# A change to a kernel

A Trainium2 kernel in Tile. Each change is traced through the code before it is run; then its result is given, and at the end why.

## The inputs

From the reference program:

~~~python
D_MODEL = 2048
BATCH = 1
SEQ = 256
DEPTH = 2
N_A_LAYERS = DEPTH // 2
N_B_LAYERS = DEPTH - N_A_LAYERS
GM_WIDTH = 2 * D_MODEL
GM_GROUPS = 16
GM_GROUP_DIM = GM_WIDTH // GM_GROUPS
CHUNK = 128
N_HEADS = 16
QK_NOPE_DIM = 128
QK_ROPE_DIM = 64
V_HEAD_DIM = 128
Q_LORA_RANK = 512
KV_LORA_RANK = 512
ATTN_WIDTH = N_HEADS * V_HEAD_DIM
ROPE_THETA = 10000.0
Q_BLOCK = 128
EPS = 1e-6
kernel_name = "yoco_gmlp_mla_adaln_trunk"
_drawn_inputs = setup_inputs
def setup_inputs(seed: int = 0) -> dict:
    key = jax.random.key(seed)
    ks = iter(jax.random.split(key, 32))
    D = D_MODEL
    def nrm(shape, std):
        return std * jax.random.normal(next(ks), shape, jnp.float32)
    return {
        "x": nrm((BATCH, SEQ, D), 1.0),
        "c": nrm((BATCH, D), 1.0),
        "ada_w": nrm((DEPTH, D, 3 * D), 0.5 * D ** -0.5),
        "ada_b": nrm((DEPTH, 3 * D), 0.02),
        "norm_g": 1.0 + nrm((DEPTH, D), 0.02),
        "a_w_in": nrm((N_A_LAYERS, D, 3 * GM_WIDTH), D ** -0.5),
        "a_ln_g": 1.0 + nrm((N_A_LAYERS, GM_WIDTH), 0.02),
        "a_ln_b": nrm((N_A_LAYERS, GM_WIDTH), 0.02),
        "a_w_s": nrm((N_A_LAYERS, GM_GROUPS, CHUNK, CHUNK), CHUNK ** -0.5),
        "a_b_s": 1.0 + nrm((N_A_LAYERS, GM_GROUPS, CHUNK), 0.1),
        "a_w_out": nrm((N_A_LAYERS, GM_WIDTH, D), GM_WIDTH ** -0.5),
        "kv_ada_w": nrm((D, 2 * D), 0.5 * D ** -0.5),
        "kv_ada_b": nrm((2 * D,), 0.02),
        "kv_norm_g": 1.0 + nrm((D,), 0.02),
        "kv_w_dkv": nrm((D, KV_LORA_RANK + QK_ROPE_DIM), D ** -0.5),
        "kv_g_kva": 1.0 + nrm((KV_LORA_RANK,), 0.02),
        "kv_w_ukv": nrm((KV_LORA_RANK, N_HEADS * (QK_NOPE_DIM + V_HEAD_DIM)), KV_LORA_RANK ** -0.5),
        "kv_g_kn": 1.0 + nrm((QK_NOPE_DIM,), 0.02),
        "kv_g_kr": 1.0 + nrm((QK_ROPE_DIM,), 0.02),
        "b_w_in": nrm((N_B_LAYERS, D, Q_LORA_RANK + ATTN_WIDTH), D ** -0.5),
        "b_g_qa": 1.0 + nrm((N_B_LAYERS, Q_LORA_RANK), 0.02),
        "b_w_uq": nrm((N_B_LAYERS, Q_LORA_RANK, N_HEADS * (QK_NOPE_DIM + QK_ROPE_DIM)), Q_LORA_RANK ** -0.5),
        "b_g_qn": 1.0 + nrm((N_B_LAYERS, QK_NOPE_DIM), 0.02),
        "b_g_qr": 1.0 + nrm((N_B_LAYERS, QK_ROPE_DIM), 0.02),
        "b_w_out": nrm((N_B_LAYERS, ATTN_WIDTH, D), ATTN_WIDTH ** -0.5),
    }
def setup_inputs(seed=0):
    import zlib
    import numpy as np
    out = dict(_drawn_inputs(seed))
    spreads = {}
    factors = {'ada_b': 3.776,
     'norm_g': 8.0,
     'a_ln_g': 8.0,
     'a_ln_b': 8.0,
     'a_b_s': 3.811,
     'kv_ada_b': 8.0,
     'kv_norm_g': 8.0,
     'kv_g_kva': 22.108,
     'kv_g_kn': 24.571,
     'kv_g_kr': 31.771,
     'b_g_qa': 8.0,
     'b_g_qn': 26.149,
     'b_g_qr': 34.051}
    for name, (base, spread) in spreads.items():
        noise = np.random.default_rng([zlib.crc32(name.encode()), seed]).standard_normal(out[name].shape)
        drawn = base * np.exp(spread * noise) if base else spread * noise
        out[name] = __import__('jax').numpy.asarray(drawn.astype(out[name].dtype))
    for name, factor in factors.items():
        out[name] = (out[name] * factor).astype(out[name].dtype)
    return out
~~~

## The kernel

This version passes the check below.

~~~python
from collections import deque
from contextlib import ExitStack, nullcontext
import concourse.bass as bass
import concourse.tile as tile
from concourse import mybir
from concourse._compat import with_exitstack
from concourse.masks import make_identity
F32 = mybir.dt.float32
F32R = mybir.dt.float32r
AF = mybir.ActivationFunctionType
ALU = mybir.AluOpType
AX = mybir.AxisListType
PSUM = bass.MemoryType.PSUM
P = 128
D = 2048
S = 256
NT = S // P
GW = 2 * D
GROUPS = 16
DN = 128
DR = 64
DV = 128
R = 512
EPS = 1e-6
KD = D // P
NB = 1024
NEG = -3.0e38
VEC_COLS = ["norm_g0", "norm_g1", "kv_norm_g", "kva", "qa", "gqn", "gkn", "bs", "bsh0", "bsc0", "bga0", "bsh1", "bsc1", "bga1", "bshk", "bsck"]
VEC_W = [KD, KD, KD, R // P, R // P, 1, 1, GROUPS] + 8 * [KD]
DQ = DN + DR
SCALE = float(DQ) ** -0.5
STAGES = (1, 1, 2, 2, 2)
TAIL = 1
AQ = 0.8
BQ = 0.7
EARLY = 4
MM = 4
BANKS = ({"mb": 2, "aux": 2}, {"mb": 1, "aux": 3}, {"tr": 1, "aux": 3})
SCRATCH = {"a": 4, "b": 4, "pair": 4, "h": 2, "sq": 2, "rm": 2}
LEAD = 2
STOP = 12
START = 3
CQ = 1.0
FQ = 0.5
QLEAD = 1
class Banks:
    def __init__(self, tc):
        self.tc, self.phase, self.ctx = tc, -1, ExitStack()
        self.mm = self.ctx.enter_context(tc.tile_pool(name="psm", bufs=MM, space=PSUM))
        self.sub = ExitStack()
        self.next()
    def next(self):
        self.sub.close()
        self.phase += 1
        self.n = -1
        self.split = BANKS[self.phase]
        self.pool = self.sub.enter_context(self.tc.tile_pool(name=f"ps{self.phase}", bufs=1, space=PSUM))
    def close(self):
        self.sub.close()
        self.ctx.close()
    def tile(self, tag, name):
        if tag == "mm":
            self.n += 1
            if self.n % (MM + self.split.get("mb", 0)) < MM:
                return self.mm.tile([P, 512], F32, tag=tag, name=name)
            tag = "mb"
        tag = tag if tag in self.split else "aux"
        return self.pool.tile([P, 512], F32, tag=tag, name=name, bufs=self.split[tag])
@with_exitstack
def trunk_kernel(ctx: ExitStack, tc: tile.TileContext, a: dict, out: bass.AP):
    nc = tc.nc
    ctx.enter_context(tc.manual_schedule(engines={nc.sync.engine}))
    const = ctx.enter_context(tc.tile_pool(name="const", bufs=1))
    big = ctx.enter_context(tc.tile_pool(name="big", bufs=13))
    wraw = ctx.enter_context(tc.tile_pool(name="wraw", bufs=4))
    wsp = ctx.enter_context(tc.tile_pool(name="wsp", bufs=4))
    tmp = ctx.enter_context(tc.tile_pool(name="tmp", bufs=2))
    sml = ctx.enter_context(tc.tile_pool(name="sml", bufs=4))
    banks = Banks(tc)
    ctx.callback(banks.close)
    def slot(name, dtype=F32):
        return big.tile([P, 2048], dtype, tag="big", name=name)
    def scratch(shape, name, tag="a", dtype=F32):
        return tmp.tile(shape, dtype, tag=tag, name=name, bufs=SCRATCH[tag])
    def bank(name, tag="aux"):
        return banks.tile(tag, name)
    crow = slot("crow")
    nc.sync.dma_start(crow[0:1, :], a["c"])
    xt = []
    for t in range(NT):
        x_sb = slot(f"x{t}")
        nc.sync.dma_start(x_sb, a["x"][t * P:(t + 1) * P, :])
        xt.append(x_sb)
    vec = const.tile([P, sum(VEC_W)], F32, name="vec")
    nc.sync.dma_start(vec, a["vecs"])
    col, o = {}, 0
    for n, w in zip(VEC_COLS, VEC_W):
        col[n] = vec[:, o:o + w]
        o += w
    s_b = slot("s_b")
    nc.scalar.activation(crow[0:1, :], crow[0:1, :], AF.Silu)
    nc.gpsimd.partition_broadcast(s_b, crow[0:1, :])
    ident = const.tile([P, P], F32, name="ident")
    make_identity(nc, ident)
    ones = const.tile([P, P], F32, name="ones")
    nc.vector.memset(ones, 1.0)
    nhalf = const.tile([P, 4], F32, name="nhalf")
    nc.vector.memset(nhalf, -0.5)
    def rstd_of(ms, n, scale=1.0):
        t = sml.tile([P, 4], F32, tag="rs0", name="rs0")
        r = sml.tile([P, 4], F32, tag="rs1", name="rs1")
        nc.vector.tensor_scalar(out=t[:, :n], in0=ms, scalar1=scale, scalar2=EPS, op0=ALU.mult, op1=ALU.add)
        nc.gpsimd.tensor_tensor(out=r[:, :n], in0=t[:, :n], in1=nhalf[:, :n], op=ALU.pow)
        return r[:, :n]
    def squares(dst, src, tag="sq"):
        j = scratch([P, src.shape[-1]], "sq", tag)
        nc.scalar.activation(j, src, AF.Square, accum_out=dst)
    def rms_rstd(pieces):
        n = len(pieces)
        ss = sml.tile([P, 4], F32, tag="ss4", name="ss4")
        for i, p in enumerate(pieces):
            squares(ss[:, i:i + 1], p, "a")
        return rstd_sum(ss, n, sum(p.shape[-1] for p in pieces))
    def rstd_sum(ss, n, width):
        if n > 1:
            sq = sml.tile([P, 1], F32, tag="ss1", name="ss1")
            nc.vector.tensor_reduce(out=sq, in_=ss[:, :n], axis=AX.X, op=ALU.add)
        else:
            sq = ss[:, 0:1]
        return rstd_of(sq, 1, 1.0 / width)
    def split(src, hi, lo):
        nc.scalar.copy(hi, src)
        nc.vector.tensor_tensor(out=lo, in0=src, in1=hi.bitcast(F32), op=ALU.subtract)
    hold = [None]
    class Ada:
        def __init__(self, name, w, c0):
            self.w, self.c0, self.k, self.name = w, c0, 0, name
            self.col = const.tile([P, KD], F32, name="col_" + name)
        def step(self):
            k, n = self.k, self.name
            r0 = self.c0 + k * P
            t = wraw.tile([P, D], F32, tag="raw", name="araw")
            nc.sync.dma_start(t, self.w[r0:r0 + P, :])
            o = self.col[:, k:k + 1]
            with tc.issue_after(hold[0].ins) if hold[0] else nullcontext():
                nc.vector.tensor_tensor_reduce(out=t, in0=t, in1=s_b, scale=1.0, scalar=col["b" + n][:, k:k + 1], op0=ALU.mult, op1=ALU.add, accum_out=o)
            if n.startswith("sc"):
                g = col[{"sc0": "norm_g0", "sc1": "norm_g1", "sck": "kv_norm_g"}[n]][:, k:k + 1]
                nc.vector.scalar_tensor_tensor(out=o, in0=o, scalar=1.0, in1=g, op0=ALU.add, op1=ALU.mult)
            self.k += 1
    ada_w, kvw = a["ada_wT"], a["kv_ada_wT"]
    ada = {
        "sh0": Ada("sh0", ada_w[0], 0), "sc0": Ada("sc0", ada_w[0], D), "ga0": Ada("ga0", ada_w[0], 2 * D),
        "sh1": Ada("sh1", ada_w[1], 0), "sc1": Ada("sc1", ada_w[1], D), "ga1": Ada("ga1", ada_w[1], 2 * D),
        "shk": Ada("shk", kvw, 0), "sck": Ada("sck", kvw, D),
    }
    background = [n for k in range(KD) for n in ("ga0",)] + [n for k in range(KD) for n in ("sh1", "sc1")] + \
                 [n for k in range(KD) for n in ("shk", "sck")] + [n for k in range(KD) for n in ("ga1",)]
    quota = [0.0]
    def bg(amount):
        quota[0] += amount
        while quota[0] >= 1.0 and background:
            quota[0] -= 1.0
            ada[background.pop(0)].step()
    def bg_until(left):
        while len(background) > left:
            ada[background.pop(0)].step()
    def gate_rows(n):
        g = slot("gate")
        for i in range(4):
            p = bank("px")
            for j in range(4):
                d = scratch([P, P], "diag", "rm")
                k = i * 4 + j
                nc.scalar.activation(d, ident, AF.Identity, scale=ada[n].col[:, k:k + 1])
                nc.tensor.matmul(p[:, j * P:(j + 1) * P], lhsT=ones, rhs=d, start=True, stop=True)
            nc.scalar.copy(g[:, i * 512:(i + 1) * 512], p)
        return g
    class Norm:
        def __init__(self, xt, name):
            self.xt = xt
            self.ts = [slot(f"{name}T{i}") for i in range(2)]
            self.st = [sml.tile([P, 4], F32, tag="st4", name="st4") for _ in range(NT)]
            self.rb = const.tile([P, S], F32, name=name + "rb")
        def chunk(self, t, q):
            src = self.xt[t][:, q * 512:(q + 1) * 512]
            squares(self.st[t][:, q:q + 1], src, "a")
            p = bank("px")
            for j in range(4):
                nc.tensor.transpose(p[:, j * P:(j + 1) * P], src[:, j * P:(j + 1) * P], ident)
            dst = self.ts[q // 2].rearrange("p (k t) -> p k t", t=S)[:, (q % 2) * 4:(q % 2) * 4 + 4, t * P:(t + 1) * P]
            nc.scalar.copy(dst, p.rearrange("p (k t) -> p k t", t=P))
        def finish(self, t):
            r = rstd_sum(self.st[t], 4, D)
            d = scratch([P, P], "diag", "rm")
            nc.vector.tensor_scalar_mul(d, ident, r)
            p = bank("px")
            nc.tensor.matmul(p[:, :P], lhsT=ones, rhs=d, start=True, stop=True)
            nc.scalar.copy(self.rb[:, t * P:(t + 1) * P], p[:, :P])
        def h(self, n, k, hi, lo, t0=0, t1=S):
            src = self.ts[k // 8][:, (k % 8) * S + t0:(k % 8) * S + t1]
            h = scratch([P, S], "h", "h")[:, :t1 - t0]
            b = ada["sh" + n].col[:, k:k + 1]
            nc.vector.scalar_tensor_tensor(out=h, in0=src, scalar=ada["sc" + n].col[:, k:k + 1], in1=self.rb[:, t0:t1], op0=ALU.mult, op1=ALU.mult)
            nc.scalar.activation(hi, h, AF.Identity, bias=b)
            return nc.vector.scalar_tensor_tensor(out=lo, in0=h, scalar=b, in1=hi.bitcast(F32), op0=ALU.add, op1=ALU.subtract)
    def small_pair():
        return [scratch([P, 2, S], g, "pair", F32R) for g in ("shi", "slo")]
    class H:
        def __init__(self, name):
            self.s = [[slot(f"{name}{'hl'[w]}{i}", F32R) for i in range(2)] for w in range(2)]
        def at(self, w, k):
            return self.s[w][k // 8][:, (k % 8) * S:(k % 8 + 1) * S]
        def lhs(self, kk):
            return lambda c, w: self.at(w, 2 * kk + c)
    def load_split(w, kk, n, nk=2):
        raw = wraw.tile([P, nk, n], F32, tag="raw", name="raw")
        nc.sync.dma_start(raw, w[kk * nk * P:(kk + 1) * nk * P, :].rearrange("(c p) n -> p c n", p=P))
        per = max(1, NB // n) if n < NB else 1
        parts = []
        for c0 in range(0, nk, per):
            hi = wsp.tile([P, per, n], F32R, tag="hi", name="hi")
            lo = wsp.tile([P, per, n], F32R, tag="lo", name="lo")
            split(raw[:, c0:c0 + per, :], hi, lo)
            parts += [(hi[:, c, :], lo[:, c, :]) for c in range(per)]
        return parts
    def mms(ps, t, lh, wt, widths, first, last):
        for c, (hi, lo) in enumerate(wt):
            for which, rhss in ((0, (hi, lo)), (1, (hi,))):
                lt = lh(c, which)[:, t * P:(t + 1) * P]
                for rhs in rhss:
                    off = 0
                    for i, wd in enumerate(widths):
                        nc.tensor.matmul(ps[i][:, :wd], lhsT=lt, rhs=rhs[:, off:off + wd],
                                         start=(first and c == 0 and which == 0 and rhs is hi),
                                         stop=(last and c == len(wt) - 1 and which == 1))
                        off += wd
    later = deque()
    def drive(items):
        items = iter(items)
        nxt = next(items, None)
        ready = nxt[0]() if nxt else None
        while nxt:
            cur, got = nxt, ready
            nxt = next(items, None)
            late = len(cur) > 3
            if nxt and not late:
                ready = nxt[0]()
            cur[1](got)
            if nxt and late:
                ready = nxt[0]()
            cur[2]()
            if later:
                later.popleft()()
    class Block:
        def __init__(self, lhs, w, nkk, widths, evac):
            self.lhs, self.w, self.nkk, self.widths, self.evac = lhs, w, nkk, widths, evac
            self.n = sum(widths)
            self.ps = None
            self.first = None
        def prepare(self, kk):
            return lambda: (load_split(self.w, kk, self.n), self.lhs(kk))
        def compute(self, kk, last=False):
            def f(got):
                fresh = self.ps is None
                if fresh:
                    if self.first:
                        self.first()
                    self.ps = [[bank("pm", "mm") for _ in self.widths] for _ in range(NT)]
                for t in range(NT):
                    mms(self.ps[t], t, got[1], got[0], self.widths, fresh, last or kk == self.nkk - 1)
            return f
        def close(self, evac=None, t=None):
            for t_ in range(NT) if t is None else (t,):
                for i, wd in enumerate(self.widths):
                    (evac or self.evac)(t_, i, self.ps[t_][i][:, :wd])
            if t is None:
                self.ps = None
        def items(self, quota=0.0, tail=0, after=None, before=None, then=None, start=0, stop=99):
            n = self.nkk - tail
            for kk in range(n):
                def post(kk=kk):
                    if kk == self.nkk - 1:
                        self.close()
                    if start <= kk < stop:
                        bg(quota)
                yield self.prepare(kk), self.compute(kk), post
            if tail:
                kks = range(n, self.nkk)
                def prep():
                    got = [self.prepare(kk)() for kk in kks]
                    if before:
                        before()
                    return got
                def comp(got):
                    for t in range(NT):
                        for j, kk in enumerate(kks):
                            mms(self.ps[t], t, got[j][1], got[j][0], self.widths, False, kk == self.nkk - 1)
                        self.close(t=t)
                        if after:
                            after(t)
                def post():
                    if then:
                        then()
                    bg(quota * tail if n < stop else 0.0)
                yield (prep, comp, post, "late") if then else (prep, comp, post)
    norm0 = Norm(xt, "x")
    for t in range(NT):
        for q in range(4):
            norm0.chunk(t, q)
        norm0.finish(t)
    h0 = H("h")
    w_in = a["a_w_in"]
    vt = [slot(f"v{i}").rearrange("p (t n) -> p t n", t=NT) for i in range(4)]
    sz = [None] * 4
    ut = slot("u0").rearrange("p (t n) -> p t n", t=NT)
    vst = const.tile([P, NT, 8, 6], F32, name="vst")
    def piece(tl, t, n):
        return tl[:, t, n * 512:(n + 1) * 512]
    def ev_v(i, t, n, ps):
        dst = piece(vt[i], t, n)
        nc.scalar.activation(dst, ps, AF.Gelu_apprx_tanh)
        nc.vector.bn_stats(vst[:, t, i * 2 + n, :], dst)
    def ev_z(i, t, n, ps):
        nc.scalar.activation(piece(sz[i], t, n), ps, AF.Silu)
    def uz(i, t, n, ps):
        u = scratch([P, 512], "ug")
        nc.scalar.activation(u, ps, AF.Gelu_apprx_tanh)
        y = piece(sz[i], t, n)
        nc.vector.tensor_tensor(out=y, in0=y, in1=u, op=ALU.mult)
    def in_block(which, i, evac):
        c0 = {"u": 0, "v": GW, "z": 2 * GW}[which] + i * NB
        return Block(h0.lhs, w_in[:, c0:c0 + NB], KD // 2, [512, 512], evac)
    sz[0] = slot("sz0").rearrange("p (t n) -> p t n", t=NT)
    blocks = [[in_block("v", i, None), vt[i], lambda t, n, ps, i=i: ev_v(i, t, n, ps)] for i in range(4)]
    blocks.append([in_block("z", 0, None), sz[0], lambda t, n, ps: ev_z(0, t, n, ps)])
    blocks.append([in_block("u", 0, None), ut, lambda t, n, ps: uz(0, t, n, ps)])
    def modulate(k):
        ada["sh0"].step()
        ada["sc0"].step()
        norm0.h("0", k, h0.at(0, k), h0.at(1, k))
    spilled = set()
    def spill(b, part):
        seen = b in spilled
        spilled.add(b)
        def ev(t, n, ps):
            p = piece(part, t, n)
            if seen:
                nc.vector.tensor_tensor(out=p, in0=ps, in1=p, op=ALU.add)
            else:
                nc.scalar.copy(p, ps)
        b.close(ev)
    def settle(b, part, fin):
        def ev(t, n, ps):
            p = piece(part, t, n)
            nc.vector.tensor_tensor(out=p, in0=ps, in1=p, op=ALU.add)
            fin(t, n, p)
        b.close(ev)
    def startup():
        order, kk0 = blocks if len(STAGES) % 2 else blocks[::-1], 0
        for s, width in enumerate(STAGES):
            final = s == len(STAGES) - 1
            ahead = [] if final else list(range(2 * (kk0 + width), 2 * (kk0 + width + STAGES[s + 1])))
            n, total, given = 0, width * len(order), 0
            for bi, (b, part, fin) in enumerate(order):
                stay = not final and bi == len(order) - 1
                for j in range(width):
                    n += 1
                    want = min(len(ahead), -(-len(ahead) * (n + LEAD) // total))
                    ks, given = ahead[given:want], max(given, want)
                    def post(b=b, part=part, fin=fin, end=j == width - 1, stay=stay, final=final, ks=ks):
                        if end and final:
                            settle(b, part, fin)
                        elif end and not stay:
                            spill(b, part)
                        if final:
                            bg(FQ)
                        for k in ks:
                            modulate(k)
                    yield b.prepare(kk0 + j), b.compute(kk0 + j, last=not stay and j == width - 1), post
            order = order[::-1]
            kk0 += width
    for k in range(2 * STAGES[0]):
        modulate(k)
    wsh = {}
    def spatial_weights():
        w = slot("wsT")
        nc.sync.dma_start(w, a["wsT"])
        wsh["T"] = w.rearrange("p (g t) -> p g t", t=P)
        nc.gpsimd.affine_select(out=wsh["T"], in_=wsh["T"], pattern=[[0, GROUPS], [1, P]], compare_op=ALU.is_ge, fill=0.0, base=0, channel_multiplier=-1)
        for t in range(NT):
            mv = sml.tile([P, 2], F32, tag="vmv", name="vmv")
            nc.vector.bn_aggr(mv, vst[:, t].rearrange("p a b -> p (a b)"))
            vr.append((mv, rstd_of(mv[:, 1:2], 1)))
    vr = []
    def ln_v(i, n):
        gb = []
        for w in ("a_ln_g", "a_ln_b"):
            row = scratch([1, 512], "lnrow", "b")
            c0 = i * NB + n * 512
            nc.sync.dma_start(row, a[w][:, c0:c0 + 512])
            g = scratch([P, 512], "lnb", "b")
            nc.gpsimd.partition_broadcast(g, row)
            gb.append(g)
        for t in range(NT):
            v = piece(vt[i], t, n)
            nc.vector.scalar_tensor_tensor(out=v, in0=v, scalar=vr[t][0][:, 0:1], in1=gb[0], op0=ALU.subtract, op1=ALU.mult)
            nc.vector.scalar_tensor_tensor(out=v, in0=v, scalar=vr[t][1], in1=gb[1], op0=ALU.mult, op1=ALU.add)
    yT = [None] * 4
    def mix(i, t, n):
        if yT[i] is None:
            yT[i] = slot(f"yT{i}").rearrange("p (f t) -> p f t", t=S)
        y = piece(sz[i], t, n)
        pmix = bank("pmix")
        for j in range(2):
            g = i * 4 + n * 2 + j
            nc.tensor.matmul(pmix[:, j * 256:(j + 1) * 256], lhsT=wsh["T"][:, g, :], rhs=piece(vt[i], t, n)[:, j * 256:(j + 1) * 256], start=True, stop=True)
        for j in range(2):
            g = i * 4 + n * 2 + j
            sl = slice(j * 256, (j + 1) * 256)
            nc.vector.scalar_tensor_tensor(out=y[:, sl], in0=pmix[:, sl], scalar=col["bs"][:, g:g + 1], in1=y[:, sl], op0=ALU.add, op1=ALU.mult)
        pt = bank("pt")
        for j in range(4):
            nc.tensor.transpose(pt[:, j * P:(j + 1) * P], y[:, j * P:(j + 1) * P], ident)
        nc.scalar.copy(yT[i][:, n * 4:n * 4 + 4, t * P:(t + 1) * P], pt.rearrange("p (f t) -> p f t", t=P))
    def rest_of_block(i):
        for n in range(2):
            later.append(lambda n=n: ln_v(i, n))
        for n in range(2):
            for t in range(NT):
                later.append(lambda n=n, t=t: mix(i, t, n))
    def gmlp():
        yield from startup()
        spatial_weights()
        attention_constants()
        rest_of_block(0)
        for i in range(1, 4):
            sz[i] = slot(f"sz{i}").rearrange("p (t n) -> p t n", t=NT)
            b = in_block("z", i, lambda t, n, ps, i=i: ev_z(i, t, n, ps))
            if i == 1:
                b.first = banks.next
            yield from b.items(AQ)
            yield from in_block("u", i, lambda t, n, ps, i=i: uz(i, t, n, ps)).items(AQ)
            rest_of_block(i)
        yield from project()
    def lhs_split(src2):
        def f(kk):
            hi, lo = small_pair()
            split(src2(kk), hi, lo)
            return lambda c, w: (hi, lo)[w][:, c, :]
        return f
    x1 = [slot(f"x1_{t}") for t in range(NT)]
    def residual(dst, x, c0, ps, gate):
        nc.vector.tensor_tensor(out=dst, in0=ps, in1=gate[:, c0:c0 + 512], op=ALU.mult)
        nc.vector.tensor_tensor(out=dst, in0=dst, in1=x, op=ALU.add)
    norm1 = Norm(x1, "z")
    gate0 = []
    def project():
        for i in range(2):
            xr = {}
            def ev_o(t, n, ps, i=i, xr=xr):
                c0 = i * NB + n * 512
                if not gate0:
                    gate0.append(gate_rows("ga0"))
                residual(x1[t][:, c0:c0 + 512], xr[t, n], c0, ps, gate0[0])
                norm1.chunk(t, 2 * i + n)
            def fetch(i=i, xr=xr):
                for t in range(NT):
                    for n in range(2):
                        c0 = i * NB + n * 512
                        xr[t, n] = scratch([P, 512], "xr", "b")
                        nc.sync.dma_start(xr[t, n], a["x"][t * P:(t + 1) * P, c0:c0 + 512])
            b = Block(lhs_split(lambda kk: yT[kk // 4][:, (kk % 4) * 2:(kk % 4) * 2 + 2, :]), a["a_w_out"][:, i * NB:(i + 1) * NB], GW // P // 2, [512, 512], ev_o)
            yield from b.items(AQ, tail=TAIL, after=early1 if i else None, then=late1 if i else None, before=fetch, stop=STOP if i else 99)
    at = {}
    def attention_constants():
        cs = scratch([P, NT, DR], "cs", "h")
        nc.sync.dma_start(cs, a["rope"])
        gr = scratch([P, 2, DR], "gr", "h")
        nc.sync.dma_start(gr, a["g_rope"].partition_broadcast(P))
        rc = const.tile([P, 2, NT, DR], F32, name="rc")
        rs = const.tile([P, 2, NT, DR], F32, name="rs")
        mask = const.tile([P, S], F32, name="mask")
        gqk = const.tile([P, 1], F32, name="gqk")
        nc.gpsimd.memset(mask, 0.0)
        nc.gpsimd.affine_select(out=mask[:, P:], in_=mask[:, P:], pattern=[[-1, P]], compare_op=ALU.is_ge, fill=NEG, base=0, channel_multiplier=1)
        for w in range(2):
            for t in range(NT):
                for h in range(2):
                    sl = slice(h * 32, (h + 1) * 32)
                    nc.gpsimd.tensor_tensor(out=rc[:, w, t, sl], in0=cs[:, t, 0:32], in1=gr[:, w, sl], op=ALU.mult)
                    nc.gpsimd.tensor_tensor(out=rs[:, w, t, sl], in0=cs[:, t, 32:64], in1=gr[:, w, sl], op=ALU.mult)
        nc.gpsimd.tensor_tensor(out=gqk, in0=col["gqn"], in1=col["gkn"], op=ALU.mult)
        at.update(rc=rc, rs=rs, mask=mask, gqk=gqk)
    def rope(dst, src, w, t, nh):
        c = at["rc"][:, w, t:t + 1, :].broadcast_to([P, nh, DR])
        s = at["rs"][:, w, t:t + 1, :].broadcast_to([P, nh, DR])
        m = scratch([P, nh, DR], "rm", "rm")
        nc.vector.tensor_tensor(out=m, in0=src, in1=s, op=ALU.mult)
        nc.vector.tensor_tensor(out=dst, in0=src, in1=c, op=ALU.mult)
        nc.vector.tensor_tensor(out=dst[:, :, 0:32], in0=dst[:, :, 0:32], in1=m[:, :, 32:64], op=ALU.subtract)
        nc.vector.tensor_tensor(out=dst[:, :, 32:64], in0=dst[:, :, 32:64], in1=m[:, :, 0:32], op=ALU.add)
    rinv = const.tile([P, NT, 16], F32, name="rinv")
    krT = const.tile([P, S], F32, name="krT")
    lat, szb, yb, gate1 = {}, {}, {}, {}
    w_b = a["b_w_in"]
    def early1(t):
        norm1.finish(t)
        if "h" not in at:
            at["h"] = H("g")
        h1 = at["h"]
        for k in range(EARLY):
            hold[0] = norm1.h("1", k, h1.at(0, k)[:, t * P:(t + 1) * P], h1.at(1, k)[:, t * P:(t + 1) * P], t * P, (t + 1) * P)
    def late1():
        h1 = at["h"]
        for k in range(EARLY, KD):
            norm1.h("1", k, h1.at(0, k), h1.at(1, k))
    def lhs_h1(kk):
        return lambda c, w: at["h"].at(w, 2 * kk + c)
    def latent(which, t, pieces, gname):
        r = rms_rstd(pieces)
        cn = scratch([P, R], "cn")
        o = 0
        for p in pieces:
            n = p.shape[-1]
            nc.scalar.activation(cn[:, o:o + n], p, AF.Identity, scale=r)
            o += n
        p = bank("px", "tr")
        for j in range(4):
            nc.tensor.transpose(p[:, j * P:(j + 1) * P], cn[:, j * P:(j + 1) * P], ident)
        if which not in lat:
            lat[which] = slot("lat" + which, F32R).rearrange("p (w k t) -> p w k t", w=2, t=S)
        lt = lat[which]
        h = scratch([P, 4, P], "hl")
        for j in range(4):
            nc.vector.tensor_scalar_mul(h[:, j, :], p[:, j * P:(j + 1) * P], col[gname][:, j:j + 1])
        split(h, lt[:, 0, :, t * P:(t + 1) * P], lt[:, 1, :, t * P:(t + 1) * P])
    def z_block(i):
        def ev(t, n, ps):
            if i not in szb:
                szb[i] = slot(f"szb{i}").rearrange("p (t n) -> p t n", t=NT)
            nc.scalar.activation(piece(szb[i], t, n), ps, AF.Silu)
        return Block(lhs_h1, w_b[:, R + i * NB:R + (i + 1) * NB], KD // 2, [512, 512], ev)
    def lhs_k(kk):
        while ada["sck"].k < 2 * kk + 2:
            ada[background.pop(0)].step()
        hi, lo = small_pair()
        for c in range(2):
            norm1.h("k", 2 * kk + c, hi[:, c, :], lo[:, c, :])
        return lambda c, w: (hi, lo)[w][:, c, :]
    half = {}
    def ev_dkv(t, n, ps):
        if n == 0:
            half[t] = ps
            return
        w = R - 288
        latent("kv", t, [half[t], ps[:, 0:w]], "kva")
        kr = ps[:, w:w + DR]
        r = rms_rstd([kr])
        kn = scratch([P, 1, DR], "kn")
        nc.scalar.activation(kn[:, 0, :], kr, AF.Identity, scale=r)
        kd = scratch([P, 2, DR], "kd")
        rope(kd[:, 0:1, :], kn, 1, t, 1)
        nc.vector.tensor_copy(kd[:, 1, :], kd[:, 0, :])
        p = bank("px", "tr")
        nc.tensor.transpose(p[:, :P], kd.rearrange("p a b -> p (a b)"), ident)
        hold[0] = nc.vector.tensor_copy(krT[:, t * P:(t + 1) * P], p[:, :P])
    def lhs_lat(which):
        return lambda c, w: lat[which][:, w, c, :]
    pairs = [None] * 8
    def head_rstd(ss, scale, n):
        t = sml.tile([P, 4], F32, tag="hms", name="hms")
        r = sml.tile([P, 4], F32, tag="hr", name="rs1")
        o = 0
        for w in scale:
            nc.vector.tensor_scalar(out=t[:, o:o + 2], in0=ss[:, o:o + 2], scalar1=1.0 / w, scalar2=EPS, op0=ALU.mult, op1=ALU.add)
            o += 2
        nc.gpsimd.tensor_tensor(out=r[:, :n], in0=t[:, :n], in1=nhalf[:, :n], op=ALU.pow)
        return r
    def keys(i):
        def prep():
            return load_split(a["kv_w_ukv"][:, i * 512:(i + 1) * 512], 0, 512, 4)
        def comp(wt):
            pairs[i]["pk"] = [bank("pk", "mm") for _ in range(NT)]
            for t in range(NT):
                mms([pairs[i]["pk"][t]], t, lhs_lat("kv"), wt, [512], True, True)
        def post():
            kT, vv = pairs[i]["kT"], pairs[i]["vv"]
            for t in range(NT):
                pv = pairs[i]["pk"][t].rearrange("p (h d) -> p h d", d=DN + DV)
                ss = sml.tile([P, 2], F32, tag="ss", name="ssk")
                for j in range(2):
                    squares(ss[:, j:j + 1], pv[:, j, 0:DN])
                nc.vector.tensor_copy(vv[:, t, :, :], pv[:, :, DN:])
                rn = head_rstd(ss, [DN], 2)
                kt = scratch([P, 2, DN], "kt")
                p = bank("px", "tr")
                for j in range(2):
                    nc.scalar.activation(kt[:, j, :], pv[:, j, 0:DN], AF.Identity, scale=rn[:, j:j + 1])
                    nc.tensor.transpose(p[:, j * P:(j + 1) * P], kt[:, j, :], ident)
                nc.scalar.copy(kT[:, :, t * P:(t + 1) * P], p[:, :2 * P].rearrange("p (h s) -> p h s", s=P))
            later.append(lambda: attend(2 * i))
            later.append(lambda: attend(2 * i + 1))
            bg(CQ)
        return prep, comp, post
    def queries(i):
        def prep():
            return load_split(a["b_w_uq"][:, i * 2 * DQ:(i + 1) * 2 * DQ], 0, 2 * DQ, 4)
        def comp(wt):
            s = slot("pair")
            pairs[i] = dict(kT=s[:, 0:512].rearrange("p (h s) -> p h s", s=S), vv=s[:, 512:1024].rearrange("p (t h d) -> p t h d", t=NT, d=DV),
                            qT=s[:, 1024:1536].rearrange("p (h s) -> p h s", s=S), qrT=s[:, 1536:1792])
            pairs[i]["pq"] = [bank("pq", "mm") for _ in range(NT)]
            for t in range(NT):
                mms([pairs[i]["pq"][t]], t, lhs_lat("q"), wt, [2 * DQ], True, True)
        def post():
            qT, qrT = pairs[i]["qT"], pairs[i]["qrT"]
            for t in range(NT):
                pv = pairs[i]["pq"][t][:, :2 * DQ].rearrange("p (h d) -> p h d", d=DQ)
                ss = sml.tile([P, 4], F32, tag="ssq", name="ssq")
                for j in range(2):
                    squares(ss[:, j:j + 1], pv[:, j, 0:DN])
                    squares(ss[:, 2 + j:3 + j], pv[:, j, DN:])
                rn = head_rstd(ss, [DN, DR], 4)
                qt = scratch([P, 2, DQ], "qt")
                for j in range(2):
                    nc.scalar.activation(qt[:, j, 0:DN], pv[:, j, 0:DN], AF.Identity, scale=rn[:, j:j + 1])
                    nc.scalar.activation(qt[:, j, DN:], pv[:, j, DN:], AF.Identity, scale=rn[:, 2 + j:3 + j])
                qro = scratch([P, 2, DR], "qro")
                rope(qro, qt[:, :, DN:], 0, t, 2)
                p = bank("px", "tr")
                for j in range(2):
                    nc.tensor.transpose(p[:, j * P:(j + 1) * P], qt[:, j, 0:DN], ident)
                nc.tensor.transpose(p[:, 2 * P:3 * P], qro.rearrange("p a b -> p (a b)"), ident)
                nc.scalar.activation(qT[:, :, t * P:(t + 1) * P], p[:, :2 * P].rearrange("p (h s) -> p h s", s=P), AF.Identity, scale=at["gqk"])
                nc.vector.tensor_copy(qrT[:, t * P:(t + 1) * P], p[:, 2 * P:3 * P])
            bg(CQ)
        return prep, comp, post
    TQ = ((0, P), (P, P + S))
    def attend(h):
        i, j = divmod(h, 2)
        kT, vv, qT, qrT = (pairs[i][n] for n in ("kT", "vv", "qT", "qrT"))
        pS = bank("pS")
        pb = j * DR
        for t, (c0, c1) in enumerate(TQ):
            nk = c1 - c0
            nc.tensor.matmul(pS[:, c0:c1], lhsT=qT[:, j, t * P:(t + 1) * P], rhs=kT[:, j, 0:nk], start=True, stop=False)
            nc.tensor.matmul(pS[:, c0:c1], lhsT=qrT[pb:pb + DR, t * P:(t + 1) * P], rhs=krT[pb:pb + DR, 0:nk], start=False, stop=True)
        pr = scratch([P, P + S], "pr", "b")
        mx = sml.tile([P, 4], F32, tag="mx", name="mx")
        for t, (c0, c1) in enumerate(TQ):
            nc.vector.tensor_tensor_reduce(out=pr[:, c0:c1], in0=pS[:, c0:c1], in1=at["mask"][:, S - (c1 - c0):], scale=1.0, scalar=-3.4e38, op0=ALU.add, op1=ALU.max, accum_out=mx[:, t:t + 1])
        nc.vector.tensor_scalar_mul(mx[:, 2:4], mx[:, 0:2], -SCALE)
        sm = sml.tile([P, NT], F32, tag="sm", name="sm")
        for t, (c0, c1) in enumerate(TQ):
            nc.scalar.activation(pr[:, c0:c1], pr[:, c0:c1], AF.Exp, bias=mx[:, 2 + t:3 + t], scale=SCALE, accum_out=sm[:, t:t + 1])
        nc.vector.reciprocal(rinv[:, :, h], sm)
        pT = bank("pT")
        pO = (pT[:, P + S:], pS[:, P + S:])
        for b in range(3):
            nc.tensor.transpose(pT[:, b * P:(b + 1) * P], pr[:, b * P:(b + 1) * P], ident)
        pts = scratch([P, P + S], "pts", "b")
        nc.vector.tensor_copy(pts, pT[:, :P + S])
        nc.tensor.matmul(pO[0], lhsT=pts[:, 0:P], rhs=vv[:, 0, j, :], start=True, stop=True)
        nc.tensor.matmul(pO[1], lhsT=pts[:, P:2 * P], rhs=vv[:, 0, j, :], start=True, stop=False)
        nc.tensor.matmul(pO[1], lhsT=pts[:, 2 * P:3 * P], rhs=vv[:, 1, j, :], start=False, stop=True)
        for t in range(NT):
            y = szb[h // 8][:, t, (h % 8) * DV:(h % 8 + 1) * DV]
            nc.vector.scalar_tensor_tensor(out=y, in0=pO[t], scalar=rinv[:, t, h:h + 1], in1=y, op0=ALU.mult, op1=ALU.mult)
        if j == 0:
            return
        if i // 4 not in yb:
            yb[i // 4] = slot(f"yb{i // 4}").rearrange("p (f t) -> p f t", t=S)
        p = bank("px")
        for jj in range(2):
            for t in range(NT):
                hh = (2 * i + jj) % 8
                nc.tensor.transpose(p[:, jj * S + t * P:jj * S + (t + 1) * P], szb[i // 4][:, t, hh * DV:(hh + 1) * DV], ident)
        nc.scalar.copy(yb[i // 4][:, (i % 4) * 2:(i % 4) * 2 + 2, :], p.rearrange("p (j t) -> p j t", t=S))
    def ev_out(t, n, ps, i):
        c0 = i * NB + n * 512
        if 0 not in gate1:
            gate1[0] = gate_rows("ga1")
        r = scratch([P, 512], "res")
        residual(r, x1[t][:, c0:c0 + 512], c0, ps, gate1[0])
        nc.scalar.dma_start(out[t * P:(t + 1) * P, c0:c0 + 512], r)
    def attention():
        yield from z_block(0).items(BQ, start=START)
        yield from Block(lhs_h1, w_b[:, 0:R], KD // 2, [512], lambda t, n, ps: latent("q", t, [ps], "qa")).items(BQ)
        b = z_block(1)
        b.first = banks.next
        yield from b.items(BQ)
        yield from Block(lhs_k, a["kv_w_dkv"], KD // 2, [288, 288], ev_dkv).items()
        for i in range(8 + QLEAD):
            if i < 8:
                yield queries(i)
            if i >= QLEAD:
                yield keys(i - QLEAD)
        for i in range(2):
            b = Block(lhs_split(lambda kk: yb[kk // 4][:, (kk % 4) * 2:(kk % 4) * 2 + 2, :]), a["b_w_out"][:, i * NB:(i + 1) * NB], KD // 2, [512, 512], lambda t, n, ps, i=i: ev_out(t, n, ps, i))
            yield from b.items(0.0, tail=TAIL if i else 0)
    def everything():
        yield from gmlp()
        yield from attention()
    drive(everything())
def _inputs(inp):
    import numpy as np
    def cols(v):
        return np.asarray(v).reshape(-1, P).T
    f = {k: np.asarray(v) for k, v in inp.items()}
    arrays = {
        "x": f["x"][0], "c": f["c"], "ada_wT": f["ada_w"].transpose(0, 2, 1), "a_w_in": f["a_w_in"][0],
        "a_ln_g": f["a_ln_g"], "a_ln_b": f["a_ln_b"], "a_w_out": f["a_w_out"][0],
        "kv_ada_wT": f["kv_ada_w"].T, "kv_w_dkv": f["kv_w_dkv"],
        "kv_w_ukv": f["kv_w_ukv"], "b_w_in": f["b_w_in"][0], "b_w_uq": f["b_w_uq"][0], "b_w_out": f["b_w_out"][0],
        "wsT": f["a_w_s"][0].transpose(2, 0, 1).reshape(P, GROUPS * P),
        "vecs": np.concatenate([cols(f["norm_g"][0]), cols(f["norm_g"][1]), cols(f["kv_norm_g"]),
                                cols(f["kv_g_kva"]), cols(f["b_g_qa"][0]), cols(f["b_g_qn"][0]), cols(f["kv_g_kn"]),
                                f["a_b_s"][0].T] + [cols(f["ada_b"][i, j * D:(j + 1) * D]) for i in range(2) for j in range(3)]
                               + [cols(f["kv_ada_b"][j * D:(j + 1) * D]) for j in range(2)], axis=1),
        "g_rope": np.stack([f["b_g_qr"][0], f["kv_g_kr"]])[None],
    }
    pos = np.arange(S, dtype=np.float32)
    inv = (np.float32(10000.0) ** (-np.arange(0, DR, 2, dtype=np.float32) / np.float32(DR))).astype(np.float32)
    ang = pos[:, None] * inv[None, :]
    arrays["rope"] = np.concatenate([np.cos(ang), np.sin(ang)], axis=1).astype(np.float32).reshape(NT, P, DR).transpose(1, 0, 2)
    return {k: np.ascontiguousarray(v) for k, v in arrays.items()}
def kernel(**inputs):
    import concourse.bacc as _bacc
    from concourse.bass_utils import run_bass_kernel_spmd as _run
    arrays = _inputs(inputs)
    nc = _bacc.Bacc("TRN2", target_bir_lowering=False, num_devices=1)
    aps = {k: nc.dram_tensor(f"in_{k}", v.shape, mybir.dt.from_np(v.dtype), kind="ExternalInput").ap() for k, v in arrays.items()}
    out = nc.dram_tensor("out_0", (S, D), F32, kind="ExternalOutput").ap()
    with tile.TileContext(nc, schedule_with_timeline_sim=True) as tc:
        trunk_kernel(tc, aps, out)
    r = _run(nc, [{f"in_{k}": v for k, v in arrays.items()}], core_ids=[0])
    return r.results[0]["out_0"].reshape(1, S, D)
~~~

## The check

Each version is built for the chip and then run in the instruction-level simulator with its race detector on. The run must end, and the outputs must be finite and agree with the reference within bounds. A version can fail by a data race, a semaphore race, a deadlock, NaN or inf, wrong values, a read of memory that it has not written, or a refusal by the build. The simulator fills memory that was never written with NaN and refuses most reads of bytes that still belong to an earlier tile. Tile gives a tile its slot at its first write; tiles of one tag take their slots in the order in which the code first writes them, while other ready work may be reordered; a deadlock over slots is found when the kernel is built.

## Change 1, to the kernel above

~~~diff
--- before.py
+++ after.py
@@ -34,8 +34,7 @@
 AQ = 0.8
 BQ = 0.7
 EARLY = 4
-MM = 4
-BANKS = ({"mb": 2, "aux": 2}, {"mb": 1, "aux": 3}, {"tr": 1, "aux": 3})
+BANKS = ({"mb": 2, "aux": 2}, {"mb": 1, "aux": 3}, {"mb": 1, "tr": 1, "aux": 2})
 SCRATCH = {"a": 4, "b": 4, "pair": 4, "h": 2, "sq": 2, "rm": 2}
 LEAD = 2
 STOP = 12
@@ -43,10 +42,11 @@
 CQ = 1.0
 FQ = 0.5
 QLEAD = 1
+WIDE = 2
 class Banks:
     def __init__(self, tc):
         self.tc, self.phase, self.ctx = tc, -1, ExitStack()
-        self.mm = self.ctx.enter_context(tc.tile_pool(name="psm", bufs=MM, space=PSUM))
+        self.mm = self.ctx.enter_context(tc.tile_pool(name="psm", bufs=2, space=PSUM))
         self.sub = ExitStack()
         self.next()
     def next(self):
@@ -54,16 +54,19 @@
         self.phase += 1
         self.n = -1
         self.split = BANKS[self.phase]
+        self.share(self.phase < len(BANKS) - 1)
         self.pool = self.sub.enter_context(self.tc.tile_pool(name=f"ps{self.phase}", bufs=1, space=PSUM))
+    def share(self, whole):
+        self.turn = 2 * ["ma"] + (2 * ["mc"] if whole else []) + self.split.get("mb", 0) * ["mb"]
     def close(self):
         self.sub.close()
         self.ctx.close()
     def tile(self, tag, name):
         if tag == "mm":
             self.n += 1
-            if self.n % (MM + self.split.get("mb", 0)) < MM:
-                return self.mm.tile([P, 512], F32, tag=tag, name=name)
-            tag = "mb"
+            tag = self.turn[self.n % len(self.turn)]
+        if tag in ("ma", "mc"):
+            return self.mm.tile([P, 512], F32, tag=tag, name=name)
         tag = tag if tag in self.split else "aux"
         return self.pool.tile([P, 512], F32, tag=tag, name=name, bufs=self.split[tag])
 @with_exitstack
@@ -253,7 +256,8 @@
             if later:
                 later.popleft()()
     class Block:
-        def __init__(self, lhs, w, nkk, widths, evac):
+        def __init__(self, lhs, w, nkk, widths, evac, tag="mm"):
+            self.tag = tag
             self.lhs, self.w, self.nkk, self.widths, self.evac = lhs, w, nkk, widths, evac
             self.n = sum(widths)
             self.ps = None
@@ -266,7 +270,7 @@
                 if fresh:
                     if self.first:
                         self.first()
-                    self.ps = [[bank("pm", "mm") for _ in self.widths] for _ in range(NT)]
+                    self.ps = [[bank("pm", self.tag) for _ in self.widths] for _ in range(NT)]
                 for t in range(NT):
                     mms(self.ps[t], t, got[1], got[0], self.widths, fresh, last or kk == self.nkk - 1)
             return f
@@ -525,7 +529,7 @@
             n = p.shape[-1]
             nc.scalar.activation(cn[:, o:o + n], p, AF.Identity, scale=r)
             o += n
-        p = bank("px", "tr")
+        p = bank("px")
         for j in range(4):
             nc.tensor.transpose(p[:, j * P:(j + 1) * P], cn[:, j * P:(j + 1) * P], ident)
         if which not in lat:
@@ -535,12 +539,13 @@
         for j in range(4):
             nc.vector.tensor_scalar_mul(h[:, j, :], p[:, j * P:(j + 1) * P], col[gname][:, j:j + 1])
         split(h, lt[:, 0, :, t * P:(t + 1) * P], lt[:, 1, :, t * P:(t + 1) * P])
-    def z_block(i):
+    def z_block(i, lo=0, hi=2, tag="mm"):
         def ev(t, n, ps):
             if i not in szb:
                 szb[i] = slot(f"szb{i}").rearrange("p (t n) -> p t n", t=NT)
-            nc.scalar.activation(piece(szb[i], t, n), ps, AF.Silu)
-        return Block(lhs_h1, w_b[:, R + i * NB:R + (i + 1) * NB], KD // 2, [512, 512], ev)
+            nc.scalar.activation(piece(szb[i], t, lo + n), ps, AF.Silu)
+        c0 = R + i * NB
+        return Block(lhs_h1, w_b[:, c0 + lo * 512:c0 + hi * 512], KD // 2, (hi - lo) * [512], ev, tag)
     def lhs_k(kk):
         while ada["sck"].k < 2 * kk + 2:
             ada[background.pop(0)].step()
@@ -562,7 +567,7 @@
         kd = scratch([P, 2, DR], "kd")
         rope(kd[:, 0:1, :], kn, 1, t, 1)
         nc.vector.tensor_copy(kd[:, 1, :], kd[:, 0, :])
-        p = bank("px", "tr")
+        p = bank("px")
         nc.tensor.transpose(p[:, :P], kd.rearrange("p a b -> p (a b)"), ident)
         hold[0] = nc.vector.tensor_copy(krT[:, t * P:(t + 1) * P], p[:, :P])
     def lhs_lat(which):
@@ -677,28 +682,36 @@
                 hh = (2 * i + jj) % 8
                 nc.tensor.transpose(p[:, jj * S + t * P:jj * S + (t + 1) * P], szb[i // 4][:, t, hh * DV:(hh + 1) * DV], ident)
         nc.scalar.copy(yb[i // 4][:, (i % 4) * 2:(i % 4) * 2 + 2, :], p.rearrange("p (j t) -> p j t", t=S))
-    def ev_out(t, n, ps, i):
-        c0 = i * NB + n * 512
-        if 0 not in gate1:
-            gate1[0] = gate_rows("ga1")
-        r = scratch([P, 512], "res")
-        residual(r, x1[t][:, c0:c0 + 512], c0, ps, gate1[0])
-        nc.scalar.dma_start(out[t * P:(t + 1) * P, c0:c0 + 512], r)
+    def out_block(lo, hi, tag="mm"):
+        def ev(t, n, ps):
+            c0 = (lo + n) * 512
+            if 0 not in gate1:
+                gate1[0] = gate_rows("ga1")
+            r = scratch([P, 512], "res")
+            residual(r, x1[t][:, c0:c0 + 512], c0, ps, gate1[0])
+            nc.scalar.dma_start(out[t * P:(t + 1) * P, c0:c0 + 512], r)
+        return Block(lhs_split(lambda kk: yb[kk // 4][:, (kk % 4) * 2:(kk % 4) * 2 + 2, :]), a["b_w_out"][:, lo * 512:hi * 512], KD // 2, (hi - lo) * [512], ev, tag)
     def attention():
         yield from z_block(0).items(BQ, start=START)
-        yield from Block(lhs_h1, w_b[:, 0:R], KD // 2, [512], lambda t, n, ps: latent("q", t, [ps], "qa")).items(BQ)
-        b = z_block(1)
+        b = Block(lhs_k, a["kv_w_dkv"], KD // 2, [288, 288], ev_dkv)
+        yield from b.items()
+        b = Block(lhs_h1, w_b[:, 0:R], KD // 2, [512], lambda t, n, ps: latent("q", t, [ps], "qa"))
         b.first = banks.next
-        yield from b.items(BQ)
-        yield from Block(lhs_k, a["kv_w_dkv"], KD // 2, [288, 288], ev_dkv).items()
-        for i in range(8 + QLEAD):
-            if i < 8:
-                yield queries(i)
-            if i >= QLEAD:
-                yield keys(i - QLEAD)
-        for i in range(2):
-            b = Block(lhs_split(lambda kk: yb[kk // 4][:, (kk % 4) * 2:(kk % 4) * 2 + 2, :]), a["b_w_out"][:, i * NB:(i + 1) * NB], KD // 2, [512, 512], lambda t, n, ps, i=i: ev_out(t, n, ps, i))
-            yield from b.items(0.0, tail=TAIL if i else 0)
+        yield from b.items(CQ)
+        fill = [z_block(1, n, n + 1, "mc").items() for n in range(2)]
+        w0 = out_block(0, 1, "mc").items()
+        fill = [f for z in fill for f in z]
+        heads = [f(i + d) for i in range(-QLEAD, 8) for f, d in ((queries, QLEAD), (keys, 0)) if 0 <= i + d < 8]
+        for i, hd in enumerate(heads):
+            for _ in range(WIDE):
+                if fill:
+                    yield fill.pop(0)
+            yield hd
+        yield from fill
+        yield from w0
+        banks.share(True)
+        yield from out_block(1, 2).items()
+        yield from out_block(2, 4).items(0.0, tail=TAIL)
     def everything():
         yield from gmlp()
         yield from attention()
~~~

### Trace

1. Hunks in order.
 - `MM` goes. Phase 2 of `BANKS` becomes mb 1, tr 1, aux 2. `WIDE = 2` is new.
 - Pool `psm` has bufs=2 and now serves the tags `ma` and `mc`.
 - `share` builds `self.turn`, and `tile` picks the tag from it.
 - `Block` takes a `tag`, used where `ps` is allocated.
 - `latent` and the krT transpose move from `tr` to aux.
 - `z_block` takes lo, hi and tag.
 - `ev_out` becomes `out_block(lo, hi, tag)`.
 - `attention` reorders: z0, dkv, q latent (with `banks.next`), then heads interleaved with two halves of z1 on `mc`, then the output blocks.

2. PSUM totals. `psm` holds 2 ma + 2 mc = 4 banks. Phase 0 adds 2+2, phase 1 adds 1+3, phase 2 adds 1+1+2. Each comes to 8, the count the Trainium skill's PSUM page gives. `self.split` is set before `self.share(...)`, so `turn` is valid in `__init__`.

3. Rotation in phases 0 and 1. The turn is ma ma mc mc mb mb, then ma ma mc mc mb. Tile n reuses the bank of n-6 or n-5. A block takes four, and `spill` or `close` of the previous block precedes the next compute, except for the staying block, which comes first in the reversed order with `ps` kept. Every reused bank's readers are earlier in the code. Closed.

4. Phase 2 rotation, ma ma mb. The q block takes n=0,1 (ma, ma); q0 takes 2,3 (mb, ma); q1 4,5; k0 6,7; q2 8 (mb), 9 (ma); k1 10 (ma), 11 (mb). Each head's banks are read only in its own `post`. `z_block(1, n, n + 1, "mc")` holds two mc banks over many items; the second half allocates after the first closes. `w0` follows both.
 `banks.share(True)` runs while the last w0 item is being prepared, after w0 took its banks. Heads and q use 34 tiles, so out_block(1,2) gets 34%5=4 (mb) and 0 (ma), and out_block(2,4) gets ma, mc, mc, mb, all released by then. Closed.

5. Aux with 2 banks. `attend` holds `pS` and `pT` together; its later `px` takes a bank whose last reader is the `scalar_tensor_tensor` into `y`, earlier in the same function. `latent` and `gate_rows` hold one each. When `banks.next` runs, dkv has closed, `half[t]` has been read, and no aux tile crosses an item.

6. Background steps: is every ga1 column written before `gate_rows("ga1")`? The list has 96. Startup's final stage gives 12×0.5=6; six blocks 48×0.8=38.4; project 12.8 and 9.6; z0 for kk 3..7 gives 3.5. The sum is 70.3, so 70 steps, with sck.k=11. `lhs_k` pops on to sck.k=16, which is 80. The q block's `items(CQ)` gives 88, and eight heads bring 96 at q4. `gate_rows` comes at w0's close. Closed. shk precedes sck in each pair, so the columns for `norm1.h("k", ...)` exist too.

7. Indices. z half n loads columns 1536+512n to 2048+512n of 2560 and writes `piece(szb[1], t, lo + n)`, lo=0 then 1. With n=512, `load_split` has per=2, one hi and one lo of 4 KiB. The output blocks cover 0–512, 512–1024 and 1024–2048, and `c0 = (lo + n) * 512` matches. The closures from `items()` bind kk by default or parameter, so flattening them into a list changes nothing.

8. Order of items: f0 f1 q0 f2 f3 q1 f4 f5 k0 f6 f7 q2 f8 f9 k1 f10 f11 q3 f12 f13 k2 f14 f15 q4 k3 q5 k4 ... k6 k7 w0. szb1 is complete at f15, item 23. attend(8) is popped after k4, item 27. attend(13) is popped at k7, 14 at the first w0 item and 15 at the second. `yb[1]` for kk=7 is read in the prepare run during w0's seventh item. Writers precede readers.

9. Slots of `big` (13). During heads: x1 2, g halves 4, szb0, latkv, latq = 9. pair0 and pair1 make 11; attend(1) adds yb0 and frees pair0; szb1 at f7 gives 12; pair2 at q2 gives 13. That seems to fit exactly.

10. Correction to step 9: `s_b` is read by every `Ada.step` and lives until q4. The counts are therefore 12 with pair1, 13 at szb1, and 14 at q2's first write of `qT`. Is that a deadlock? pair1 ends in attend(3), which needs k1's post. That needs the single `tr` bank, held by q2's transposes until `qT` is written. This route is closed.

11. Another release: the second z half, kk=3 (f11), makes the last read of the two g tiles for k 0..7. Does f11 depend on pair2?
 - Its matmuls use mc banks, freed by z half 0, whose szb1 write has slot 13.
 - Its weights use `wsp`, 4 slots each for hi and lo: f8 1, f9 1, k1 2, then f10 and f11 need f8's and f9's tiles or older, freed by matmuls.
 - k1's matmuls need banks 10 and 11. Bank 11 (mb) waits for q2's tile 8, whose readers are the squares and the `qt` activations, none of which writes pair2.
 - Scratch `a`: q2 t=0 releases `qt` and `qro` through transposes into the free tr bank; t=1 holds two of four. k1's `kt` may take the others, and f8 to f11 use none.
 - Sync DMAs stay in code order, but none here waits on pair2: raw tiles are read by `split` or by the Ada reduce.
 - No other `big` tile is first written between q2 and f11; pair3 comes at q3.
 So other ready work reaches f11, two slots come free and pair2 is placed. After that attend(3) frees pair1 and the count stays below 13. The suspicion closes, on condition that the scheduler passes the blocked `qT` write, as the stated rule lets it.

12. Other rings. `pair` scratch holds two pairs of two for the current and next item, used only in dkv and the output blocks. Raw tiles are consumed in the same prepare or step. `hold[0]` becomes the krT copy earlier than before; the Ada reduces placed after it depend only backwards. dkv loads precede them on sync.

13. PSUM accumulation. z halves and heads interleave open groups, but in different banks, so no `first_mm` clears another group's bits under the Trainium skill's PSUM rule. The last `mms` of each block sets stop as before.

14. Weighing. Values, indices, columns and banks all close. The riskiest new access is the first write of pair2 into the full `big` pool; f11's matmuls, reading `at["h"].at(w, 2 * kk + c)` for the last time at kk=3, release what it needs. The remaining risk is a slot deadlock at build. The forecast is a pass.

Verdict before the run: it passes the check (chance of passing: 75 in 100).

### Result

The version passed the check.

## Why change 1 passed

A near version deadlocked:

~~~text
DeadlockException: Deadlock detected!
Tile hi_9625 (needed by I-9627, InstTensorCopy from kernel.py::133) is waiting for a slot of tag 'hi' (without tag= or offset=, a tile's tag is its name) of pool 'wsp' (bufs=4); all of that tag's slots are held by hi_9549, hi_9553, hi_9583, hi_9587.
Tile pm_9598 (needed by I-9612, InstMatmult from kernel.py::235) is waiting for a slot of tag 'ma' of pool 'psm' (bufs=2); all of that tag's slots are held by pm_9595, pm_9596.
[cut]
~~~

From that version to this one:

~~~diff
--- before.py
+++ after.py
@@ -55,6 +55,8 @@
         self.n = -1
         self.split = BANKS[self.phase]
-        self.turn = 2 * ["ma"] + (2 * ["mc"] if self.phase < len(BANKS) - 1 else []) + self.split.get("mb", 0) * ["mb"]
+        self.share(self.phase < len(BANKS) - 1)
         self.pool = self.sub.enter_context(self.tc.tile_pool(name=f"ps{self.phase}", bufs=1, space=PSUM))
+    def share(self, whole):
+        self.turn = 2 * ["ma"] + (2 * ["mc"] if whole else []) + self.split.get("mb", 0) * ["mb"]
     def close(self):
         self.sub.close()
@@ -708,4 +710,5 @@
         yield from fill
         yield from w0
+        banks.share(True)
         yield from out_block(1, 2).items()
         yield from out_block(2, 4).items(0.0, tail=TAIL)
~~~

`out_block(2, 4)` opens four accumulators at once, `[[bank("pm", self.tag) for _ in self.widths] for _ in range(NT)]`, and all four stay open until its tail. In phase 2 the rotation without `mc` is ma, ma, mb, which is three banks. The q block and the heads draw 34 "mm" tiles (n=0 to 33), and `out_block(1, 2)` draws n=34 and 35.

In the near version, n=36 to 39 modulo 3 gives ma, ma, mb, ma. The fourth tile asks for an `ma` slot that its own block holds. The message shows this: `pm_9598` waits for `ma`, held by `pm_9595` and `pm_9596`; 9597 is likely the `mb` tile. The wait on `hi_9625` is likely the consequence, since split weights stay held behind matmuls that cannot run.

Here `banks.share(True)` restores ma, ma, mc, mc, mb. Modulo 5, n=36 to 39 gives ma, mc, mc, mb, four different banks. The `mc` pair is free once `w0` closes. The other tight place, the 13 `big` slots, is relieved by the last reads at kk=3 of the second z half.

The deciding rule comes from the code and the message: tiles open together need as many slots of their tags. The simulator pass settles nothing about the chip.

The trace in hindsight. The forecast was right. Step 4 decided it: "ma, mc, mc, mb" for `out_block(2, 4)` is correct, though it never worked out the rotation without the call.

Step 4 is false in "while the last w0 item is being prepared": `drive` fetches the next item after that preparation and before its compute. `w0` uses `mc` explicitly, so nothing changes.

Step 9 is false in "= 9" and "fit exactly": `s_b` makes 10, and 14 slots are wanted at pair2. Step 10 corrects this.

Step 12 is false in "used only in dkv and the output blocks": `project` also draws `pair` through `lhs_split`.

The pass settles the slot doubt of step 11, which relied on the stated reordering rule.

To carry over. When a kernel splits accumulator banks into tags and rotates over them, count for every later block how many tiles it holds open together and map its counter values onto the rotation in force at that point, including any restore call.
